# A change to a kernel

A Trainium2 kernel in raw Bass. Each change is traced through the code before it is run; then its result is given, and at the end why.

## The inputs

From the reference program:

~~~python
D_MODEL = 2048
BATCH = 1
SEQ = 256
DEPTH = 1
DEC_BATCH = 8
DEC_SEQ = 8
PAST_LEN = 2048
PAGE_SIZE = 128
E_A = D_MODEL // 2
HA = 4
DA = E_A // HA
CHUNK = 128
HB = 4
E_B = D_MODEL // 2
DV = E_B // HB
DK = DV // 2
K_B = HB * DK
GATE_RANK = 16
GATE_TAU = 16.0
GLA_CHUNK = 16
PLE_DIM = 256
EPS = 1e-6
SPLIT_SIZES = (E_A, E_A, E_A, K_B, K_B, E_B, E_B, GATE_RANK, D_MODEL, D_MODEL)
N_IN = sum(SPLIT_SIZES)
kernel_name = "hybrid_gmlp_gla_gated_merge_step"
_drawn_inputs = setup_inputs
def setup_inputs(seed: int = 0) -> dict:
    key = jax.random.key(seed)
    ks = jax.random.split(key, 20)
    f32 = jnp.float32
    nrm = lambda k, shape, scale: jax.random.normal(k, shape, f32) * scale
    return {
        "x_prompt": nrm(ks[0], (BATCH, SEQ, D_MODEL), 1.0),
        "x_sample": nrm(ks[1], (DEC_BATCH, DEC_SEQ, D_MODEL), 1.0),
        "p_prompt": nrm(ks[2], (DEPTH, BATCH, SEQ, PLE_DIM), 1.0),
        "p_sample": nrm(ks[3], (DEPTH, DEC_BATCH, DEC_SEQ, PLE_DIM), 1.0),
        "state_gla": nrm(ks[4], (DEPTH, DEC_BATCH, HB, DK, DV), 0.5),
        "g_pre": 1.0 + nrm(ks[5], (DEPTH, D_MODEL), 0.05),
        "w_in": nrm(ks[6], (DEPTH, D_MODEL, N_IN), D_MODEL ** -0.5),
        "g_v": 1.0 + nrm(ks[7], (DEPTH, E_A), 0.05),
        "w_s": nrm(ks[8], (DEPTH, HA, CHUNK, CHUNK), CHUNK ** -0.5),
        "b_s": 1.0 + nrm(ks[9], (DEPTH, HA, CHUNK), 0.1),
        "w_a2": nrm(ks[10], (DEPTH, GATE_RANK, K_B), GATE_RANK ** -0.5),
        "b_a": nrm(ks[11], (DEPTH, K_B), 0.1),
        "g_o": 1.0 + nrm(ks[12], (DEPTH, HB, DV), 0.05),
        "w_pa": nrm(ks[13], (DEPTH, E_A, D_MODEL), E_A ** -0.5),
        "w_pb": nrm(ks[14], (DEPTH, E_B, D_MODEL), E_B ** -0.5),
        "w_o": nrm(ks[15], (DEPTH, D_MODEL, D_MODEL), D_MODEL ** -0.5),
        "g_post": 1.0 + nrm(ks[16], (DEPTH, D_MODEL), 0.05),
        "w_pg": nrm(ks[17], (DEPTH, D_MODEL, D_MODEL), D_MODEL ** -0.5),
        "w_pe": nrm(ks[18], (DEPTH, PLE_DIM, D_MODEL), PLE_DIM ** -0.5),
    }
def setup_inputs(seed=0):
    import zlib
    import numpy as np
    out = dict(_drawn_inputs(seed))
    spreads = {}
    factors = {}
    for name, (base, spread) in spreads.items():
        noise = np.random.default_rng([zlib.crc32(name.encode()), seed]).standard_normal(out[name].shape)
        drawn = base * np.exp(spread * noise) if base else spread * noise
        out[name] = __import__('jax').numpy.asarray(drawn.astype(out[name].dtype))
    for name, factor in factors.items():
        out[name] = (out[name] * factor).astype(out[name].dtype)
    return out
~~~

## The kernel

This version passes the check below. Parts that the changes do not touch are left out, as marked.

~~~python
from contextlib import ExitStack, contextmanager
import concourse.bass as bass
import numpy as np
from concourse import mybir
F32, F32R, I32 = mybir.dt.float32, mybir.dt.float32r, mybir.dt.int32
ACT = mybir.ActivationFunctionType
ALU = mybir.AluOpType
P = 128
D = 2048
SEQ, CHUNK = 256, 128
DEC_B, DEC_L = 8, 8
DEC = DEC_B * DEC_L
T = SEQ + DEC
EA = EB = D // 2
HA, HB = 4, 4
WAVE = 4
DV, DK = EB // HB, EB // HB // 2
RANK, TAU, EPS = 16, 16.0, 1e-6
PLE = 256
KX = D // P
KE = EA // P
UK = 8
BLK = 32
NBLK = SEQ // BLK
MID = BLK // 2 - 1
GRP = BLK // DEC_L
# ... lines 27 to 30 left out
S_VA = S_ZB + KE
S_ZA = S_VA + KE
# ... lines 33 to 40 left out
C_ID, C_ONE, C_ATT, C_ATS, C_RESET = 0, P, 2 * P, 3 * P, 3 * P + DEC
C_LOWER = C_RESET + T
C_CONSTS = C_LOWER + 1
class Tally:
    def __init__(self, sem, value=0):
        self.sem, self.base, self.k = sem, value, 0
    @property
    def value(self):
        return self.base + self.k
    def up(self, ins):
        ins.then_inc(self.sem, 1)
        self.k += 1
    def next(self, eng, n=1):
        self.k += n
        eng.wait_ge(self.sem, self.value)
# ... lines 56 to 66 left out
def build(nc, A, O):
    ctx = ExitStack()
    with ctx:
        XC = 8
        XB = KX // XC
        def sem(name):
            return ctx.enter_context(nc.semaphore(name))
        KB = 1024
# ... lines 75 to 78 left out
        def at(name, off, shape, dtype=F32):
            assert off + int(np.prod(shape[1:])) * 4 <= total, name
            return nc.alloc_sbuf_tensor_at(name, shape, dtype, offset=start + off)
        W0, XG0, M0, Y0, X0, C0 = 0, 48 * KB, 88 * KB, 128 * KB, 168 * KB, 188 * KB
        TB = T * 4
# ... lines 84 to 94 left out
        slot = HB * TB
# ... lines 96 to 108 left out
        alr = at("a_lr", M0 + 7 * slot + 2 * KB, [P, T])
        alr_hi = at("a_lr_hi", M0 + 6 * slot, [P, T], F32R)
        alr_hl = at("a_lr_hi_and_lo", M0 + 6 * slot + TB, [P, T], F32R)
        wa_hi = at("w_a2_hi", M0 + 4 * slot, [P, HB * DK], F32R)
        wa_lo = at("w_a2_lo", M0 + 4 * slot + 2 * KB, [P, HB * DK], F32R)
        q_64 = at("q_64", M0 + 7 * slot, [P, HB, 2, 64])
        q_128 = at("q_128", M0 + 7 * slot + 2 * KB, [P, HB, P])
        v_parts = at("v_parts", M0 + 4 * slot, [DEC, 2, EB], F32R)
        k_parts = at("k_parts", M0 + 6 * KB, [DEC, 2, HB * DK], F32R)
        k_ts = at("k_tokens_dec", M0 + 3 * slot, [DEC, HB * DK])
        o_sb = at("o", M0 + 2 * slot, [P, KE, T])
        q_x = at("q_among_zeros", M0 + 7 * slot, [P, HB, DEC_B, BLK])
        oq = at("o_old_states", M0 + 5 * slot + 2 * TB, [P, DEC_B // GRP, DV])
        za_gate = at("za_gate", M0, [P, KE, T])
        va_t = at("va_tokens", Y0 + 28 * KB, [P, 2, EA])
        wb = at("w_s_dec_rows", Y0 + 21 * KB, [P, DEC_L + 1, KE, DEC_L])
        sp_part = at("spatial_dec_part", Y0 + 15 * KB, [P, KE, DEC])
        ws_0 = at("w_s_t_0", M0 + 7 * slot, [P, HA, CHUNK])
# ... lines 127 to 134 stand in the diff
        kx_t = at("k_stacked_rows", Y0 + 8 * KB, [P, DEC_B, DK], F32R)
        v_ts = at("v_tokens_dec", Y0 + 12 * KB, [DEC, EB])
        att_s = at("att_dec", Y0 + 16 * KB, [DEC, HB, DEC])
        st = at("state", Y0 + 17 * KB, [P, KE, DK])
        v_t = at("v_tokens", Y0 + 20 * KB, [P, 2, EB])
        v_hi = at("v_tokens_hi", M0 + 12 * KB, [P, KE, 2, P], F32R)
        v_lo = at("v_tokens_lo", Y0 + 20 * KB, [P, 2, EB], F32R)
        ak = at("att_and_kd", Y0 + 28 * KB, [P, 2, HB, SEQ + DK])
        ak_hi_0 = at("att_and_kd_hi_0", M0, [P, HB, SEQ + DK], F32R)
        ak_hi_1 = [at(f"att_and_kd_hi_1{n}", o, [P, HB // 2, P + DK], F32R) for n, o in enumerate((Y0 + 18 * KB, M0 + 28 * KB))]
        AK_PARTS = ((0, 0, HB, ak_hi_0), (1, 0, HB // 2, ak_hi_1[0]), (1, HB // 2, HB, ak_hi_1[1]))
        ak_lo = at("att_and_kd_lo", Y0 + 28 * KB, [P, 2, HB, SEQ + DK], F32R)
        wr_raw = at("w_alr_raw", Y0 + 23 * KB, [P, KX, BLK])
        wr = at("w_alr_scaled", Y0 + 25 * KB, [P, KX, BLK])
# ... lines 149 to 156 stand in the diff
        x_sb = at("x_sb", X0, [P, KX, T])
        v_sb = at("v_b", X0, [P, KE, T])
        va_sb = at("v_a", X0, [P, KE, T])
        sp_sb = at("spatial", X0, [P, KE, T])
        zb_gate = at("zb_gate", X0 + 10 * KB, [P, KE, T])
        mo_sb = at("mo", X0, [P, KX, T])
        off = C0
        small = {}
        for name, shape in (("params", [P, C_PARAMS]), ("consts", [P, C_CONSTS]), ("w_s_t", [P, HA, CHUNK]),
                            ("b_s_sb", [P, HA, CHUNK]), ("decays", [P, HB, 2 * NBLK + 8]),
                            ("r_tok", [P, T]), ("tmp", [P, 4, T]), ("sig", [P, 2, T]), ("warm", [P, 8])):
            if name == "tmp":
                last_parts = at("last_squares_parts", off + 2 * TB, [P, 2, T], F32R)
            small[name] = at(name, off, shape)
            off += -(-int(np.prod(shape[1:])) * 4 // 32) * 32
        ones_r = at("ones_r", off, [P, P], F32R)
        par, con, wst, bs = (small[n] for n in ("params", "consts", "w_s_t", "b_s_sb"))
        decays, r_tok, tmp, sig = (small[n] for n in ("decays", "r_tok", "tmp", "sig"))
        ident, ones = con[:, C_ID:C_ID + P], con[:, C_ONE:C_ONE + P]
# ... lines 176 to 178 left out
            return x[:, :, SEQ:T].rearrange("p h (b t) -> p b h t", t=DEC_L)
        bank = [ctx.enter_context(nc.psum_tensor(f"bank{b}", [P, 512], F32)) for b in range(8)]
        VT_STEPS = {S_V + 5: (0, 4), S_V + 7: (4, 2), S_ZB: (6, 2), S_ZB + 2: (8, 8), S_ZB + 5: (16, 8), S_ZB + 6: (24, 8)}
        KT_STEPS = {S_ZB + 3: (0, 8), S_ZB + 4: (8, 8)}
# ... lines 183 to 189 stand in the diff
        Q_BANKS = (6, 7, 0, 1)
        NORM_BANK = 3
        x_loaded = [sem(f"x_loaded{c}") for c in range(XC)]
        x_first, w_first = sem("x_first_loaded"), sem("w_first_loaded")
# ... lines 194 to 209 left out
        sq_ready, last_squared = sem("sq_ready"), sem("last_squared")
        o_squared = sem("o_squared")
        sum_done = sem("sum_done")
        var_ready = sem("var_ready")
        r_ready = sem("r_ready")
        r_stored, r_spread = sem("r_heads_stored"), sem("r_o_loaded")
# ... lines 216 to 225 left out
        rows_stored, rows_loaded = sem("rows_stored"), sem("rows_loaded")
        op_done, op_copied = sem("o_and_state_done"), sem("o_and_state_copied")
        vp_hi, vp_lo = sem("v_tokens_rounded"), sem("v_tokens_split")
        ak_rounded, ak_split = sem("att_and_kd_rounded"), sem("att_and_kd_split")
# ... lines 230 to 236 stand in the diff
        wb_loaded, sp_dec_ready = sem("w_s_dec_rows_loaded"), sem("sp_dec_ready")
        samples_gated = sem("samples_gated")
        sp_done, sp_read = sem("sp_done"), sem("sp_read")
        s0_loaded = [sem(f"s0_loaded{b}") for b in range(DEC_B)]
        s0_stored = [sem(f"s0_stored{b}") for b in range(DEC_B)]
        st_stored, cv_stored = sem("st_stored"), sem("cv_stored")
# ... lines 243 to 248 left out
        p_loaded, p_rounded, p_split = sem("p_loaded"), sem("p_rounded"), sem("p_split")
        xr_loaded = [sem(f"xr_loaded{c}") for c in range(4)]
        pe_read, last_kept, last_done = sem("pe_read"), sem("last_kept"), sem("last_done")
# ... lines 252 to 258 stand in the diff
        @block.sync
        def _(sp):
            def load_x(c):
# ... lines 262 to 268 left out
            for k in (2, 3):
                half = slice(WAVE * (k % 2), WAVE * (k % 2) + WAVE)
                sp.dma_start(x_sb[:, k:k + 1, :], A["x_t"][:, k:k + 1, :]).then_inc(x_third if k == 2 else x_loaded[1], 16)
                sp.dma_start(raw[:, 1, half], A["w_units"][1][:, half]).then_inc(w_third if k == 2 else raw_loaded[1], 16)
# ... lines 273 to 278 left out
            for u in range(4, 8):
                sp.wait_ge(lo_ready, u - 3)
                load_unit(u)
                if u == 5:
                    for dst, name in ((con, "consts"), (wa2, "w_a2_rows"), (wst, "w_s_t"), (bs, "b_s_rows")):
                        sp.dma_start(dst[:], A[name]).then_inc(consts_loaded, 16)
            def store_part(part, twin):
                sp.dma_start(v_rows[:, twin, part], v_parts[:, part, :].bitcast(F32)).then_inc(rows_stored, 16)
                sp.dma_start(k_rows[:, part, twin], k_parts[:, part, :].bitcast(F32)).then_inc(rows_stored, 16)
            def load_rows(h):
                rows = slice(BLK * h, BLK * h + BLK)
# ... lines 290 to 316 left out
        def _(act):
            sig_t, m_full_t, out_t = Tally(sig_done), Tally(m_full), Tally(out_ready)
            def copy_o_and_state(i):
                act.wait_ge(op_done, i + 1)
                act.activation(o_sb[:, i, 0:SEQ], bank[OP_BANKS[i]][:, 0:SEQ], ACT.Copy).then_inc(op_copied, 1)
                act.activation(st[:, i, :], bank[OP_BANKS[i]][:, SEQ:SEQ + DK], ACT.Copy).then_inc(op_copied, 1)
            def split_hi(s, i=None, halves=(0, 1)):
                for half in halves:
# ... lines 325 to 329 left out
                    act.activation(whi[:, q], raw[:, q], ACT.Copy).then_inc(hi_ready, 1)
# ... lines 331 to 333 left out
            act.activation(small["warm"][0:1, 1:2], ak[0:1, 1, 0, P:P + 1], ACT.Copy).then_inc(tables_loaded, 1)
            for c in range(XC):
                for k in (2 * c, 2 * c + 1):
# ... lines 337 to 343 left out
                    if k:
                        act.activation(xhi[:, k, :], x_sb[:, k, :], ACT.Copy, scale=col(C_GPRE, k)).then_inc(x_rounded, 1)
                    if k in (0, 2):
                        act.wait_ge(w_third if c else w_first, 16)
                        act.activation(whi[:, c, 0:WAVE], raw[:, c, 0:WAVE], ACT.Copy).then_inc(hi_half, 1)
                    if k in (1, 3):
                        act.wait_ge(raw_loaded[c], 16)
                        act.activation(whi[:, c, WAVE:UK], raw[:, c, WAVE:UK], ACT.Copy).then_inc(hi_ready, 1)
                if c > 1:
# ... lines 353 to 355 left out
                    act.activation(whi[:, c % 4], raw[:, c % 4], ACT.Copy).then_inc(hi_ready, 1)
                act.activation(squares[:, 2 * c:2 * c + 2, :], x_sb[:, 2 * c:2 * c + 2, :], ACT.Square).then_inc(squared, 1)
            def root(n, out, x):
                act.wait_ge(var_ready, n)
                act.activation(out, x, ACT.Sqrt).then_inc(r_ready, 1)
            for s in range(S_K + 2, S_V):
                split_hi(s)
                if s == S_K + 3:
                    act.wait_ge(consts_loaded, 16 * 4)
                    act.wait_ge(sq_ready, 1)
                    act.activation(wa_hi[:], wa2[:], ACT.Copy).then_inc(wa_rounded, 1)
# ... lines 367 to 372 left out
            for t, s in enumerate(range(S_V, S_ZB)):
                split_hi(s)
                if t == 1:
                    act.wait_ge(spans_ready, 4)
                    act.activation(q_dec[:], cum[:], ACT.Exp, scale=1 / TAU).then_inc(exps_ready, 1)
                    act.activation(k_mid[:], q_mid[:], ACT.Exp, scale=-1 / TAU).then_inc(exps_ready, 1)
                if t == 2:
                    act.wait_ge(exps_ready, 2)
                    act.activation(q_mid[:], q_mid[:], ACT.Exp, scale=1 / TAU).then_inc(exps_ready, 1)
                    act.activation(k_dec[:], k_dec[:], ACT.Exp, scale=1 / TAU).then_inc(exps_ready, 1)
# ... lines 383 to 387 left out
            def finish(b):
                act.wait_ge(st_ready, HB * (b + 1))
# ... lines 390 to 399 left out
            for t, s in enumerate(range(S_ZB, S_VA)):
# ... lines 401 to 405 left out
                if t == 0:
                    act.wait_ge(att_done, 1)
                    act.wait_ge(att_masked, 3)
                    for sub in range(2):
                        r0, r1 = 2 * BLK * sub, 2 * BLK * sub + BLK
                        part = bank[6][:, 0:P].rearrange("p (h t) -> p h t", h=HB)
                        for c in range(2):
                            act.activation(ak[r0:r1, c, :, P * c + r1:P * c + r1 + BLK], part[r0 + BLK * c:r1 + BLK * c],
                                           ACT.Copy).then_inc(att_copied, 1)
                    part = bank[7][:, 0:2 * P].rearrange("p (h t) -> p h t", h=HB)
# ... lines 416 to 420 left out
                if t == 2:
                    act.wait_ge(vts_ready, 2 * (P // BLK))
                    act.activation(v_parts[:, 0, :], v_ts[:], ACT.Copy).then_inc(parts_hi, 1)
                    act.wait_ge(kts_ready, 2 * (P // BLK))
                    act.activation(k_parts[:, 0, :], k_ts[:], ACT.Copy).then_inc(parts_hi, 1)
# ... lines 426 to 437 left out
            for c, s in enumerate(range(S_VA, S_ZA)):
                if c == 0:
# ... lines 440 to 444 left out
                    act.wait_ge(op_copied, 2 * KE)
                    act.dma_start(O["st_prompt"].rearrange("i v d -> v i d"), st[:]).then_inc(st_stored, 16)
                split_hi(s)
                if c == 2:
                    act.wait_ge(st_stored, 16)
                    load_s0(4)
                    act.dma_start(wb[:], A["w_s_dec_rows"]).then_inc(wb_loaded, 16)
                if c == 0:
                    act.wait_ge(q_zeroed, 1)
                    for n in range(GRP):
                        act.activation(q_x[:, :, n::GRP, DEC_L * n:DEC_L * n + DEC_L],
                                       q_dec[:, :, SEQ:T].rearrange("p h (b t) -> p h b t", t=DEC_L)[:, :, n::GRP, :],
                                       ACT.Copy).then_inc(q_ready, 1)
                    act.wait_ge(q_ready, GRP)
# ... lines 459 to 464 left out
                    load_s0(7)
                if c >= 2:
                    finish(c - 2)
            for b, s in enumerate(range(S_ZA, S_U)):
# ... lines 469 to 505 stand in the diff
            act.wait_ge(cv_stored, 16)
            for j, s in enumerate(range(S_U, S_GATE)):
                split_hi(s)
                act.wait_ge(y_full, j + 1)
                act.activation(yhi[0][:, j, :], tmp[:, 2 + j % 2, :], ACT.Copy).then_inc(y_rounded, 1)
                act.wait_ge(yb_full, j + 1)
                act.activation(yhi[1][:, j, :], o_sb[:, j, :], ACT.Copy, scale=col(C_GO, j)).then_inc(y_rounded, 1)
            with repeat(act, KX // 2, {sig_t: 4, m_full_t: 2}) as i:
                for b in range(2):
                    for g in range(3):
                        n = 3 * b + g
                        for half in range(2):
                            q = 2 * (n % 2) + half
                            turn = 16 * ((S_GATE + n + 2) // 2 + 1)
                            used = 2 * (S_GATE + n + 2) + half - 3
                            act.wait_ge(raw_loaded[q], 48 * i + turn)
                            act.wait_ge(units_used, 12 * i + used)
                            act.activation(whi[:, q], raw[:, q], ACT.Copy).then_inc(hi_ready, 1)
# ... lines 524 to 526 left out
                        else:
                            m_full_t.next(act)
                            act.activation(mhi[:, 2 * i + b, :], tmp[:, 2, :], ACT.Copy).then_inc(m_rounded, 1)
# ... lines 530 to 536 left out
            act.activation(p_hi[:], p_raw[:], ACT.Copy).then_inc(p_rounded, 1)
# ... lines 538 to 543 left out
            act.activation(tmp[:, 0, :], bank[(S_WO + KX - 1) % 2][:, 0:T], ACT.Square).then_inc(last_squared, 1)
# ... lines 545 to 548 left out
            def round_h(k):
                act.wait_ge(h_full, k + 1)
                act.activation(mhi[:, k, :], h_sb[:, k, :], ACT.Copy).then_inc(h_rounded, 1)
            for n in range(4):
                act.wait_ge(units_used, 2 * S_PE + n + 1)
                for c in range(4 if n < 3 else 3):
                    act.activation(pe_out[:, 4 * n + c, :], bank[PE_BANKS[n][c]][:, 0:T], ACT.Copy).then_inc(pe_read, 1)
                if n == 3:
                    act.activation(last_hi[:], whi[:, 3, UK - PLE // P:UK].bitcast(F32), ACT.Copy).then_inc(last_kept, 1)
# ... lines 558 to 562 left out
                act.activation(whi[:, n], raw[:, n], ACT.Copy).then_inc(hi_ready, 1)
            round_h(6)
            round_h(7)
            for c in range(4, KX // 2):
# ... lines 567 to 569 left out
                act.activation(whi[:, q], raw[:, q], ACT.Copy).then_inc(hi_ready, 1)
# ... lines 571 to 600 left out
        def _(dve):
            own = Tally(dve_own)
# ... lines 603 to 606 left out
            st_t = Tally(st_ready)
            def then(ins):
                own.up(ins)
                dve.wait_ge(dve_own, own.value)
            def low(q, ready, used):
                dve.wait_ge(hi_ready, ready)
                dve.wait_ge(units_used, used)
                dve.tensor_tensor(wlo[:, q], raw[:, q], whi[:, q].bitcast(F32), ALU.subtract).then_inc(lo_ready, 1)
            def split_lo(s, i=None):
                for half in range(2):
                    u = 2 * (s + 2) + half
                    low(2 * (s % 2) + half, *((u + 1, u - 3) if i is None else (4 * i + (u + 1), 4 * i + (u - 3))))
            def sums(s, i=None, by=4):
                dve.wait_ge(units_used, 2 * s + 2 if i is None else by * i + (2 * s + 2))
            def variance(out, src, n):
                then(dve.tensor_scalar(out, src, 1.0 / n, EPS, ALU.mult, ALU.add))
                dve.reciprocal(out, out).then_inc(var_ready, 1)
            dve.wait_ge(par_loaded, 16)
            def add_squares(c):
                dve.wait_ge(squared, c + 1)
                then(dve.tensor_tensor(squares[:, 0:2, :], squares[:, 0:2, :], squares[:, 2 * c:2 * c + 2, :], ALU.add))
# ... lines 628 to 660 left out
            def add_in_parts(parts, total, x, y):
                own.up(dve.tensor_tensor(parts[:, 0, :], x, y, ALU.add))
                then(dve.tensor_tensor(total, x, y, ALU.add))
                return dve.tensor_tensor(parts[:, 1, :], total, parts[:, 0, :].bitcast(F32), ALU.subtract)
            add_in_parts(sq_parts, squares[:, 4, :], squares[:, 0, :], squares[:, 1, :]).then_inc(sq_ready, 1)
            dve.wait_ge(consts_loaded, 16 * 4)
            dve.tensor_copy(ones_r[:], ones).then_inc(ones_set, 1)
# ... lines 668 to 678 left out
            for s in range(S_K + 2, S_V):
# ... lines 680 to 682 left out
                if s == S_K + 3:
                    dve.wait_ge(sum_done, 1)
                    variance(tmp[:, 0, :], bank[5][:, 0:T], D)
                    dve.wait_ge(r_ready, 1)
# ... lines 687 to 689 left out
                    dve.scalar_tensor_tensor(alr_hl[:, :], alr_hi[:, :].bitcast(F32), con[:, C_LOWER:C_LOWER + 1],
                                             alr[:, :], ALU.mult, ALU.add).then_inc(alr_ready, 1)
# ... lines 692 to 700 left out
                if s == S_Q + 2:
# ... lines 702 to 704 left out
                    dve.wait_ge(dve_own, own.value)
                    dve.scalar_tensor_tensor(cum[:], k_dec[:], -1.0, k_dec[:], ALU.mult, ALU.min)\
                       .then_inc(absneg_ready, 1)
                if s == S_Q + 3:
# ... lines 709 to 713 left out
                    dve.wait_ge(dve_own, own.value)
# ... lines 715 to 734 left out
            def gla_inputs(t):
# ... lines 736 to 753 left out
                elif t == 5:
# ... lines 755 to 757 left out
                    dve.wait_ge(dve_own, own.value)
# ... lines 759 to 763 left out
            def k_dec_to_tokens(n):
                ct, pf = n // 4, n % 4
                rows, to = slice(BLK * ct, BLK * ct + BLK), slice(BLK * pf, BLK * pf + BLK)
                dve.transpose(k_ts[rows, :].rearrange("p (h f) -> p h f", f=DK)[:, :, to],
                              k_dec[to, :, SEQ + BLK * ct:SEQ + BLK * ct + BLK]).then_inc(kts_ready, 1)
            def v_dec_to_tokens(n):
                ct, pf = n // 4, n % 4
                rows, to = slice(BLK * ct, BLK * ct + BLK), slice(BLK * pf, BLK * pf + BLK)
                dve.transpose(v_ts[rows, :].rearrange("p (i f) -> p i f", f=P)[:, :, to],
                              v_sb[to, :, SEQ + BLK * ct:SEQ + BLK * ct + BLK]).then_inc(vts_ready, 1)
            def v_to_tokens(n):
                tiles, ct, pf = slice(4 * (n // 16), 4 * (n // 16) + 4), n // 4 % 4, n % 4
                rows, to = slice(BLK * ct, BLK * ct + BLK), slice(BLK * pf, BLK * pf + BLK)
# ... lines 777 to 779 left out
            def some_v_to_tokens(s):
                if s in VT_STEPS:
                    first, n = VT_STEPS[s]
                    dve.wait_ge(acc_read, S_V + 4 if first + n <= 16 else S_V + KE)
                    for m in range(first, first + n):
                        v_to_tokens(m)
            for t, s in enumerate(range(S_V, S_ZB)):
# ... lines 787 to 793 left out
                if t >= 6:
                    dve.wait_ge(dve_own, own.value)
# ... lines 796 to 803 left out
            def k_to_tokens(n):
                ct, pf = n // 4, n % 4
                rows, to = slice(BLK * ct, BLK * ct + BLK), slice(BLK * pf, BLK * pf + BLK)
# ... lines 807 to 809 left out
            for t, s in enumerate(range(S_ZB, S_VA)):
                split_lo(s)
                gate_input(s, t)
                if t == 0:
                    dve.wait_ge(att_zeroed, 3)
                    dve.wait_ge(att_done, 1)
                    for c in range(2):
                        for g in range(4):
                            b0, b1 = BLK * g, BLK * g + BLK
# ... lines 819 to 833 left out
                if s in KT_STEPS:
                    first, n = KT_STEPS[s]
# ... lines 836 to 838 left out
            def new_state(b):
                dve.wait_ge(kv_done, b + 1)
                dve.wait_ge(oq_done, b + 1)
                for h in range(HB):
                    kv = bank[4 + h][:, DV * (b % 2):DV * (b % 2) + DV]
                    st_t.up(dve.scalar_tensor_tensor(s0[b][:, h, :], s0[b][:, h, :],
                                                     decays[:, h, DDEC + b:DDEC + b + 1], kv, ALU.mult, ALU.add))
            def va_to_tokens(n):
                tiles = slice(4 * (n // 16), 4 * (n // 16) + 4)
                pf, ct = n // 4 % 4, n % 4
                rows, to = slice(BLK * pf, BLK * pf + BLK), slice(BLK * ct, BLK * ct + BLK)
                x = va_sb[rows, tiles, 0:SEQ].rearrange("p i (c t) -> p i c t", t=BLK)[:, :, ct::4, :]
                dst = va_t[to, :, :].rearrange("p c (i f) -> p i c f", f=P)
                dve.transpose(dst[:, tiles, :, rows], x).then_inc(vat_ready, 1)
# ... lines 853 to 857 left out
            for c, s in enumerate(range(S_VA, S_ZA)):
                if c >= 2:
                    new_state(c - 2)
                some_to_tokens(c)
                split_lo(s)
                sums(s)
                acc_t.up(dve.tensor_tensor(va_sb[:, c, :], bank[s % 2][:, 0:T], r, ALU.mult))
            cv_s = cv[:].rearrange("p i (b s) -> p i b s", s=DEC_L)
            sum_s = sp_sb[:, :, SEQ:T].rearrange("p i (b t) -> p i b t", t=DEC_L)
            part_s = sp_part[:].rearrange("p i (b t) -> p i b t", t=DEC_L)
            def spatial_dec(positions):
                for n in positions:
                    x = cv_s[:, :, :, n:n + 1].to_broadcast([P, KE, DEC_B, DEC_L - n])
                    w = wb[:, n, :, n:].unsqueeze(2).to_broadcast([P, KE, DEC_B, DEC_L - n])
                    if n == 0:
                        then(dve.tensor_tensor(sum_s, x, w, ALU.mult))
# ... lines 874 to 895 stand in the diff
                if b >= 4:
                    dve.wait_ge(sp_done, b // 2 - 1)
                    for c in range(2):
                        i = 2 * (b - 4) + c
                        h = i // 2
                        dve.scalar_tensor_tensor(sp_sb[:, i, 0:SEQ].rearrange("p (c t) -> p c t", t=CHUNK),
                                                 bank[SP_BANKS[i]][:, 0:SEQ].rearrange("p (c t) -> p c t", t=CHUNK), col(C_GV, i),
                                                 bs[:, h:h + 1, :].to_broadcast([P, 2, CHUNK]), ALU.mult, ALU.add)\
# ... lines 904 to 910 left out
                if b == 6:
                    spatial_dec(range(5, DEC_L))
                    dve.tensor_tensor(sum_s, sum_s, wb[:, DEC_L].unsqueeze(2).to_broadcast([P, KE, DEC_B, DEC_L]), ALU.add)\
# ... lines 914 to 923 left out
            for j, s in enumerate(range(S_U, S_GATE)):
# ... lines 925 to 932 left out
                dve.wait_ge(acc_read, acc_t.value)
                dve.tensor_tensor(tmp[:, 2 + j % 2, :], tmp[:, j % 2, :], za_gate[:, j, :], ALU.mult).then_inc(y_full, 1)
# ... lines 935 to 939 left out
            with repeat(dve, KX // 2, {acc_t: 6, sig_t: 4, own: 2, m_full_t: 2, m_round_t: 2}) as i:
                for b in range(2):
# ... lines 942 to 952 left out
                    dve.wait_ge(acc_read, acc_t.value)
# ... lines 954 to 958 left out
            def wo_sums(s, i=None, j=None):
# ... lines 960 to 963 left out
                if s == S_WO + KX - 1:
                    dve.wait_ge(last_squared, 1)
                    dve.wait_ge(sq_ready, 3)
                    add_in_parts(last_parts, tmp[:, 1, :], tmp[:, 0, :], sig[:, 0, :]).then_inc(sum_last, 1)
# ... lines 968 to 979 left out
            dve.wait_ge(sum_done, 4)
# ... lines 981 to 983 left out
            dve.reciprocal(r_tok[:, :], r_tok[:, :]).then_inc(var_ready, 1)
# ... lines 985 to 988 left out
            def h_add(k):
# ... lines 990 to 992 left out
                dve.tensor_tensor(h_sb[:, k, :], h_sb[:, k, :], mo_sb[:, k, :], ALU.add).then_inc(h_full, 1)
# ... lines 994 to 997 left out
            dve.wait_ge(acc_read, acc_t.value)
            dve.wait_ge(r_ready, 4)
# ... lines 1000 to 1015 left out
            def output(j, b, pe_j=None):
                sig_t.next(dve)
                acc_t.up(dve.tensor_tensor(tmp[:, b, :], sig[:, b, :], pe_out[:, j, :] if pe_j is None else pe_j, ALU.mult))
                dve.wait_ge(acc_read, acc_t.value)
                out_t.up(dve.tensor_tensor(pe_out[:, j, :], tmp[:, b, :], h_sb[:, j, :], ALU.add))
                dve.wait_ge(out_ready, out_t.value)
# ... lines 1022 to 1025 left out
            with repeat(dve, KX // 2 - 3, {sig_t: 2, acc_t: 2, out_t: 2}) as i:
                for b in range(2):
                    split_lo(S_PG + WAVE + b, i)
# ... lines 1029 to 1033 left out
        def _(pool):
            own = Tally(pool_own)
            def then(ins):
                own.up(ins)
                pool.wait_ge(pool_own, own.value)
            for x in (ak[:, 1, :, P:SEQ], ak[:, 0, :, 0:P], att_s[:]):
                pool.memset(x, 0.0).then_inc(att_zeroed, 1)
            pool.wait_ge(consts_loaded, 16 * 4)
            pool.affine_select(out=wst[:], in_=wst[:], compare_op=ALU.is_ge, fill=0.0, base=0,
                               pattern=[[0, HA], [1, CHUNK]], channel_multiplier=-1).then_inc(ws_masked, 1)
            def add_squares(x, first, last):
# ... lines 1045 to 1056 stand in the diff
            def split_v(first, n):
                pool.wait_ge(vp_hi, first // 4 + 1)
                x = v_t[:, :, P * first:P * (first + n)].rearrange("p c (i f) -> p c i f", f=P)
                lo = v_lo[:, :, P * first:P * (first + n)].rearrange("p c (i f) -> p c i f", f=P)
                hi = v_hi[:, first:first + n].rearrange("p i c f -> p c i f")
# ... lines 1062 to 1068 left out
            for t in range(KE):
# ... lines 1070 to 1073 left out
                if t == 0:
                    pool.wait_ge(att_done, 1)
                    pool.memset(q_x[:].bitcast(F32), 0.0).then_inc(q_zeroed, 1)
# ... lines 1077 to 1082 left out
                if t == 5:
                    split_v(0, 4)
                    split_att_and_kd(3, SEQ, SEQ + DK)
            pool.wait_ge(rows_stored, 16 * 8)
# ... lines 1087 to 1105 stand in the diff
                        pool.wait_ge(sp_dec_ready, 1)
                        pool.tensor_tensor(za_gate[:, :, SEQ:T], za_gate[:, :, SEQ:T], sp_sb[:, :, SEQ:T], ALU.mult)\
                            .then_inc(samples_gated, 1)
                    pool.wait_ge(sp_read, 2 * (b - 3))
                    pool.wait_ge(gate_ready, KE + b + 1)
# ... lines 1111 to 1119 stand in the diff
            with repeat(pool, KX - 3, {own: 2}) as i:
                pool.wait_ge(acc_read, i + (S_WO + 2))
                then(pool.tensor_tensor(sig[:, 1, :], mo_sb[:, i + 1, :], mo_sb[:, i + 1, :], ALU.mult))
                then(pool.tensor_tensor(sig[:, 0, :], sig[:, 0, :], sig[:, 1, :], ALU.add))
            pool.wait_ge(acc_read, S_WO + KX - 1)
            then(pool.tensor_tensor(sig[:, 1, :], mo_sb[:, KX - 2, :], mo_sb[:, KX - 2, :], ALU.mult))
            pool.tensor_tensor(sig[:, 0, :], sig[:, 0, :], sig[:, 1, :], ALU.add).then_inc(sq_ready, 1)
        @block.tensor
        def _(pe):
            def product(acc, q, hi, lo, k0, first, last, used=True, wait_k=None):
                for k in range(UK):
# ... lines 1131 to 1133 left out
                    pe.matmul(acc, h, hi[:, k0 + k, :], start=first and k == 0, stop=False)
# ... lines 1135 to 1148 left out
            def sum_parts(acc, parts):
                pe.matmul(acc, ones_r[:], parts[:, 0, :], start=True, stop=False)
                return pe.matmul(acc, ones_r[:], parts[:, 1, :], start=False, stop=True)
            def sum_partitions(acc, x):
                return pe.matmul(acc, ones, x, start=True, stop=True)
# ... lines 1154 to 1194 left out
            pe.wait_ge(sq_ready, 1)
            pe.wait_ge(ones_set, 1)
            sum_parts(bank[5][:, 0:T], sq_parts).then_inc(sum_done, 1)
# ... lines 1198 to 1260 left out
            def sequences(b0):
                for b in (b0, b0 + 1):
                    for h in range(HB):
                        rows = slice(BLK * h, BLK * h + BLK)
                        m = pe.matmul(bank[4 + h][:, DV * (b % 2):DV * (b % 2) + DV], kx_t[rows, b, :], vx_t[rows, b, :],
                                      start=True, stop=True)
                    m.then_inc(kv_done, 1)
# ... lines 1268 to 1283 stand in the diff
                step(s, xhi, xlo)
                if c == 1:
                    pe.wait_ge(rows_loaded, 16 * 2 * HB)
                    pe.wait_ge(vts_ready, 2 * (P // BLK))
                    pe.wait_ge(q_ready, GRP)
                if c % 2:
                    if c > 1:
                        pe.wait_ge(st_ready, HB * (c - 1))
                    sequences(c - 1)
# ... lines 1293 to 1324 stand in the diff
                                          (wst if t else ws_0)[:, i // 2, :], start=True, stop=True)
                    m.then_inc(sp_done, 1)
            for j, s in enumerate(range(S_U, S_GATE)):
                step(s, xhi, xlo)
            with repeat(pe, KX // 2, {}) as i:
                for b in range(2):
# ... lines 1331 to 1335 left out
                    for half in range(2):
                        ready(2 * s + half, i, 12)
                        product(bank[2 + half][:, 0:T], 2 * (s % 2) + half, yhi[half], ylo[half], 0, True, True)
# ... lines 1339 to 1344 left out
            for n in range(4):
# ... lines 1346 to 1348 left out
                for c in range(4 if n < 3 else 3):
                    if n == 0 and c == 3:
                        pe.wait_ge(sum_last, 1)
                        pe.wait_ge(ones_set, 1)
                        sum_parts(bank[NORM_BANK][:, 0:T], last_parts).then_inc(sum_done, 1)
# ... lines 1354 to 1394 left out
def constants():
# ... lines 1396 to 1401 left out
    c[:, C_ATS:C_ATS + DEC] = np.tile((s // DEC_L == t // DEC_L) & (t >= s), (P // DEC, 1))
# ... lines 1403 to 1407 left out
def kernel(**inputs):
# ... lines 1409 to 1418 left out
    at = [0]
    def add(w, c):
# ... lines 1421 to 1423 left out
    def add_wave(w, cols):
        for u in range(KX // 2):
            rows = w[2 * u * P:2 * (u + 1) * P].reshape(2, P, -1)
# ... lines 1427 to 1478 left out
~~~

## The check

Each version is built for the chip and then run in the instruction-level simulator with its race detector on. The run must end, and the outputs must be finite and agree with the reference within bounds. A version can fail by a data race, a semaphore race, a deadlock, NaN or inf, wrong values, a read of memory that it has not written, or a refusal by the build. The simulator fills memory that was never written with NaN and refuses most reads of bytes that still belong to an earlier tile.

## Change 1, to the kernel above

~~~diff
--- before.py
+++ after.py
@@ -127,8 +127,8 @@
         cv = at("v_new", M0 + 7 * slot + 2 * KB, [P, KE, DEC])
         v_sq = at("v_sq", M0 + 5 * slot, [P, T])
         v_sum = at("v_sum", M0 + 5 * slot + TB, [P, T])
-        r_o = at("r_o", M0 + 6 * slot, [P, HB, T])
-        r_heads = at("r_heads", M0 + 5 * slot, [P, T])
+        r_o = at("r_o", M0 + 6 * slot, [P, HB, SEQ])
+        r_heads = at("r_heads", M0 + 39 * KB, [P, SEQ])
         mhi = at("m_hi", M0, [P, KX, T], F32R)
         mlo = at("m_lo", M0 + 20 * KB, [P, KX, T], F32R)
         vx_t = at("v_stacked_rows", Y0, [P, DEC_B, DV], F32R)
@@ -149,8 +149,8 @@
         places = [at(f"state_dec{n}", o, [P, HB, DV]) for n, o in
                   enumerate((M0 + 4 * slot, M0, M0 + 4 * KB, Y0 + 17 * KB, Y0 + 24 * KB, M0 + 6 * slot))]
         s0 = [places[n] for n in (0, 1, 2, 4, 3, 5, 0, 4)]
-        o_sq = at("o_sq", Y0, [P, HB, 2, T])
-        o_sum = at("o_sum", Y0 + 10 * KB, [P, HB, T])
+        o_sq = at("o_sq", M0 + 8 * KB, [P, 2, SEQ])
+        o_sum = at("o_sum", Y0 + 36 * KB, [P, HB, SEQ])
         yhi = [at(n, Y0 + o * KB, [P, KE, T], F32R) for n, o in (("ya_hi", 0), ("yb_hi", 20))]
         ylo = [at(n, Y0 + o * KB, [P, KE, T], F32R) for n, o in (("ya_lo", 10), ("yb_lo", 30))]
         h_sb = at("h", Y0, [P, KX, T])
@@ -183,7 +183,8 @@
         OP_BANKS = (0, 2, 3, 4, 5, 6, 7, 1)
         PE_BANKS = ((4, 5, 6, 7), (0, 1, 2, 3), (4, 5, 6, 7), (0, 1, 2, 3))
         VAT_STEPS = (0, 0, 0, 0, 4, 4, 4, 4, 0, 3, 5, 5, 3)
-        O_NORM = S_ZA + 5
+        R_VA, R_OS = 2 * DEC, 2 * DEC + 2
+        OT_STEPS = {5: (0, 6), 6: (6, 4), 7: (10, 6)}
         D64, D128, DDEC = NBLK, NBLK + 4, NBLK + 5
         PG_BANKS = (4, 5, 6, 7)
         SP_BANKS = (2, 3, 5, 6, 7, 4, 2, 3)
@@ -230,7 +231,8 @@
         q_zeroed, q_ready = sem("q_zeroed"), sem("q_among_zeros_ready")
         oq_done, oq_copied = sem("o_old_states_done"), sem("o_old_states_copied")
         kv_done, st_ready = sem("kv_done"), sem("st_ready")
-        o_done, o_copied = sem("o_done"), sem("o_copied")
+        o_turned, os_squared = sem("o_turned"), sem("o_samples_squared")
+        vs_split = sem("va_squares_split")
         ws_masked = sem("ws_masked")
         va_normed, vat_ready = sem("va_normed"), sem("vat_ready")
         ws_scaled = sem("ws_scaled")
@@ -252,7 +254,7 @@
         sum_last, hn_ready, h_full, h_rounded, h_split = sem("sum_last"), sem("hn_ready"), sem("h_full"), sem("h_rounded"), sem("h_split")
         out_ready, out_stored = sem("out_ready"), sem("out_stored")
         dve_own, act_own, pool_own = sem("dve_own"), sem("act_own"), sem("pool_own")
-        r_rows = nc.dram_tensor("r_rows", (HB, T), F32, kind="Internal").ap()
+        r_rows = nc.dram_tensor("r_rows", (HB, SEQ), F32, kind="Internal").ap()
         v_rows = nc.dram_tensor("v_rows", (DEC_B, 2, 2, DEC_L, EB), F32, kind="Internal").ap()
         k_rows = nc.dram_tensor("k_rows", (DEC_B, 2, 2, DEC_L, HB * DK), F32, kind="Internal").ap()
         block = ctx.enter_context(nc.Block())
@@ -469,37 +471,34 @@
                 if b == 0:
                     act.wait_ge(oq_done, DEC_B)
                     for g in range(2):
-                        act.activation(oq[:, g, :], bank[2 + g][:, 0:DV], ACT.Copy).then_inc(oq_copied, 1)
+                        act.activation(oq[:, g, :], bank[2][:, DV * g:DV * g + DV], ACT.Square, accum_out=small["warm"][:, 4 + g:5 + g])\
+                           .then_inc(os_squared, 1)
                 split_hi(s)
                 if b == 0:
-                    root(2, tmp[:, 2, 0:DEC + 2], tmp[:, 2, 0:DEC + 2])
+                    root(2, r_heads[:, :], r_heads[:, :])
+                    root(3, tmp[:, 3, DEC:2 * DEC + 4], tmp[:, 3, DEC:2 * DEC + 4])
                     act.wait_ge(ws_masked, 1)
-                    act.wait_ge(r_ready, 2)
+                    act.wait_ge(os_squared, 2)
+                    act.wait_ge(r_ready, 3)
                     for n, dst in enumerate((ws_0, wst)):
-                        act.activation(dst[:], wst[:], ACT.Copy, scale=tmp[:, 2, DEC + n:DEC + n + 1]).then_inc(ws_scaled, 1)
+                        act.activation(dst[:], wst[:], ACT.Copy, scale=tmp[:, 3, R_VA + n:R_VA + n + 1]).then_inc(ws_scaled, 1)
+                    for g in range(2):
+                        act.activation(oq[:, g, :], bank[2][:, DV * g:DV * g + DV], ACT.Copy, scale=tmp[:, 3, R_OS + g:R_OS + g + 1])\
+                           .then_inc(oq_copied, 1)
+                    act.dma_start(r_rows, r_heads[0:P:BLK, :]).then_inc(r_stored, 16)
                 sigmoid(s)
                 if b == 0:
                     finish(6)
-                if b == 1:
-                    act.wait_ge(o_done, 1)
-                    part = bank[3][:, :].rearrange("p (i g h t) -> p i h g t", i=2, g=2, h=HB)
-                    for i in range(2):
-                        act.activation(o_sb[:, i::2, SEQ:T].rearrange("p h (g t) -> p h g t", g=2), part[:, i],
-                                       ACT.Copy).then_inc(o_copied, 1)
                 if b == 1:
                     finish(7)
                 if b == 2:
                     act.wait_ge(va_normed, 1)
                     act.dma_start(O["cv"].rearrange("i p t -> p i t"), cv[:]).then_inc(cv_stored, 16)
-                if s == O_NORM:
-                    root(3, r_heads[:, :], r_heads[:, :])
-                    act.wait_ge(r_ready, 3)
-                    act.dma_start(r_rows, r_heads[0:P:BLK, :]).then_inc(r_stored, 16)
-                if s == O_NORM + 1:
+                if b == 6:
                     act.wait_ge(r_stored, 16)
                     act.wait_ge(s0_stored[5], 16)
                     act.dma_start(r_o[:].rearrange("p h t -> p (h t)"), r_rows.rearrange("h t -> (h t)").unsqueeze(0)
-                                  .to_broadcast([P, HB * T])).then_inc(r_spread, 16)
+                                  .to_broadcast([P, HB * SEQ])).then_inc(r_spread, 16)
             act.wait_ge(st_stored, 16)
             for b in range(DEC_B):
                 act.wait_ge(s0_stored[b], 16)
@@ -874,22 +873,47 @@
                     else:
                         then(dve.tensor_tensor(part_s[:, :, :, n:], x, w, ALU.mult))
                         then(dve.tensor_tensor(sum_s[:, :, :, n:], sum_s[:, :, :, n:], part_s[:, :, :, n:], ALU.add))
+            def norm_columns():
+                own.up(dve.tensor_scalar(tmp[:, 2, :], bank[3][:, 0:T], 1.0 / EA, EPS, ALU.mult, ALU.add))
+                dve.wait_ge(os_squared, 2)
+                then(dve.tensor_scalar(small["warm"][:, 4:6], small["warm"][:, 4:6], 1.0 / DV, EPS, ALU.mult, ALU.add))
+                for ct in range(P // BLK):
+                    rows = slice(BLK * ct, BLK * ct + BLK)
+                    own.up(dve.transpose(tmp[rows, 3, 0:2 * BLK].rearrange("p (c j) -> p c j", c=2),
+                                         tmp[rows, 2, 0:SEQ].rearrange("p (c q t) -> p c q t", c=2, t=BLK)[:, :, ct, :]))
+                dve.reciprocal(tmp[:, 3, DEC:2 * DEC], tmp[:, 2, SEQ:T])
+                dve.wait_ge(dve_own, own.value)
+                dve.reciprocal(tmp[:, 3, R_VA:R_VA + 2], tmp[:, 3, 0:2 * BLK:BLK])
+                dve.reciprocal(tmp[:, 3, R_OS:R_OS + 2], small["warm"][:, 4:6]).then_inc(var_ready, 1)
+            def o_to_features(n):
+                h, q = n // 4, n % 4
+                rows, to = slice(BLK * h, BLK * h + BLK), slice(BLK * q, BLK * q + BLK)
+                dve.transpose(o_sb[to, 2 * h:2 * h + 2, SEQ:T].rearrange("p i (g t) -> p i g t", t=BLK),
+                              oq[rows, :, :].rearrange("p g (i q f) -> p i g q f", i=2, f=BLK)[:, :, :, q, :]).then_inc(o_turned, 1)
             for b, s in enumerate(range(S_ZA, S_U)):
+                if b == 0:
+                    dve.wait_ge(sum_done, 2)
+                    variance(r_heads[:, :], bank[3][:, 0:SEQ], DV)
                 if b < 2:
                     new_state(DEC_B - 2 + b)
+                if b == 0:
+                    dve.wait_ge(sq_ready, 2)
+                    add_in_parts(last_parts, v_sum[:, :], v_sum[:, :], v_sq[:, :]).then_inc(vs_split, 1)
                 if b < 5:
                     some_to_tokens(KE + b)
                 split_lo(s)
                 if b == 0:
-                    dve.wait_ge(sum_done, 2)
-                    variance(tmp[:, 2, 0:DEC + 2], bank[2][:, 0:DEC + 2], EA)
+                    dve.wait_ge(sum_done, 3)
+                    norm_columns()
                 gate_input(s, KE + b)
-                if s == O_NORM:
-                    dve.wait_ge(sum_done, 3)
-                    variance(r_heads[:, :], bank[4][:, 0:T], DV)
+                if b in OT_STEPS:
+                    first, n = OT_STEPS[b]
+                    dve.wait_ge(oq_copied, 2)
+                    for m in range(first, first + n):
+                        o_to_features(m)
                 if b == 1:
-                    dve.wait_ge(r_ready, 2)
-                    then(dve.tensor_tensor(cv[:], va_sb[:, :, SEQ:T], tmp[:, 2, 0:DEC].unsqueeze(1).to_broadcast([P, KE, DEC]),
+                    dve.wait_ge(r_ready, 3)
+                    then(dve.tensor_tensor(cv[:], va_sb[:, :, SEQ:T], tmp[:, 3, DEC:2 * DEC].unsqueeze(1).to_broadcast([P, KE, DEC]),
                                            ALU.mult))
                     dve.tensor_tensor(cv[:], cv[:], par[:, C_GV:C_GV + KE].unsqueeze(2).to_broadcast([P, KE, DEC]), ALU.mult)\
                        .then_inc(va_normed, 1)
@@ -1045,12 +1069,12 @@
                 if first:
                     then(pool.tensor_tensor(v_sum[:, :], x, x, ALU.mult))
                 else:
-                    then(pool.tensor_tensor(v_sq[:, :], x, x, ALU.mult))
-                    add = pool.tensor_tensor(v_sum[:, :], v_sum[:, :], v_sq[:, :], ALU.add)
+                    square = pool.tensor_tensor(v_sq[:, :], x, x, ALU.mult)
                     if last:
-                        add.then_inc(sq_ready, 1)
+                        square.then_inc(sq_ready, 1)
                     else:
-                        then(add)
+                        then(square)
+                        then(pool.tensor_tensor(v_sum[:, :], v_sum[:, :], v_sq[:, :], ALU.add))
             def gate(n, out):
                 pool.wait_ge(sig_done, n + 1)
                 pool.tensor_tensor(out, tmp[:, n % 2, :], sig[:, n % 2, :], ALU.mult).then_inc(gate_ready, 1)
@@ -1087,19 +1111,18 @@
             for c in range(KE):
                 pool.wait_ge(acc_read, S_VA + c + 1)
                 add_squares(va_sb[:, c, :], c == 0, c == KE - 1)
+                if 2 <= c < 2 + HB:
+                    h = c - 2
+                    pool.wait_ge(op_copied, 2 * KE)
+                    if h:
+                        pool.wait_ge(o_squared, h)
+                    o_h = o_sb[:, 2 * h:2 * h + 2, 0:SEQ]
+                    then(pool.tensor_tensor(o_sq[:], o_h, o_h, ALU.mult))
+                    pool.tensor_tensor(o_sum[:, h, :], o_sq[:, 0, :], o_sq[:, 1, :], ALU.add).then_inc(o_squared, 1)
             for b in (1, 2):
                 pool.wait_ge(s0_stored[b], 16)
             for b in range(KE):
                 gate(KE + b, za_gate[:, b, :])
-                if b == 1:
-                    pool.wait_ge(o_copied, 2)
-                    pool.wait_ge(st_stored, 16)
-                if 1 <= b <= 2:
-                    for h in (2 * b - 2, 2 * b - 1):
-                        o_h = o_sb[:, 2 * h:2 * h + 2, :]
-                        then(pool.tensor_tensor(o_sq[:, h], o_h, o_h, ALU.mult))
-                        add = pool.tensor_tensor(o_sum[:, h, :], o_sq[:, h, 0, :], o_sq[:, h, 1, :], ALU.add)
-                        add.then_inc(o_squared, 1)
                 if b >= 4:
                     if b == KE - 1:
                         pool.wait_ge(gate_ready, 2 * KE)
@@ -1111,9 +1134,10 @@
                     for i in (2 * b - 8, 2 * b - 7):
                         pool.tensor_tensor(za_gate[:, i, 0:SEQ], za_gate[:, i, 0:SEQ], sp_sb[:, i, 0:SEQ], ALU.mult)\
                             .then_inc(branch_gated, 1)
+            pool.wait_ge(o_turned, HB * (P // BLK))
             for j in range(KE):
                 pool.wait_ge(r_spread, 16)
-                then(pool.tensor_tensor(o_sb[:, j, :], o_sb[:, j, :], r_o[:, j // 2, :], ALU.mult))
+                then(pool.tensor_tensor(o_sb[:, j, 0:SEQ], o_sb[:, j, 0:SEQ], r_o[:, j // 2, :], ALU.mult))
                 pool.tensor_tensor(o_sb[:, j, :], o_sb[:, j, :], zb_gate[:, j, :], ALU.mult).then_inc(yb_full, 1)
             pool.wait_ge(acc_read, S_WO + 1)
             then(pool.tensor_tensor(sig[:, 0, :], mo_sb[:, 0, :], mo_sb[:, 0, :], ALU.mult))
@@ -1268,16 +1292,21 @@
                 if b0 == 0:
                     for g in range(2):
                         for h in range(HB):
-                            pe.matmul(bank[2 + g][BLK * h:BLK * h + BLK, 0:DV],
+                            pe.matmul(bank[2][BLK * h:BLK * h + BLK, DV * g:DV * g + DV],
                                       att_s[BLK * g:BLK * g + BLK, h, BLK * g:BLK * g + BLK],
                                       v_ts[BLK * g:BLK * g + BLK, DV * h:DV * h + DV], start=True, stop=False,
                                       skip_group_check=True)
                 for b in (b0, b0 + 1):
                     pe.wait_ge(s0_loaded[b], 16)
                     for h in range(HB):
-                        m = pe.matmul(bank[2 + b // GRP][BLK * h:BLK * h + BLK, 0:DV], q_x[:, h, b, :],
+                        m = pe.matmul(bank[2][BLK * h:BLK * h + BLK, DV * (b // GRP):DV * (b // GRP) + DV], q_x[:, h, b, :],
                                       s0[b][:, h, :], start=False, stop=b % GRP == GRP - 1, skip_group_check=True)
                     m.then_inc(oq_done, 1)
+                if b0 == DEC_B - 2:
+                    pe.wait_ge(o_squared, HB)
+                    for h in range(HB):
+                        m = pe.matmul(bank[3][BLK * h:BLK * h + BLK, 0:SEQ], ones[:, 0:BLK], o_sum[:, h, :], start=True, stop=True)
+                    m.then_inc(sum_done, 1)
             for c, s in enumerate(range(S_VA, S_ZA)):
                 if c < 2:
                     pe.wait_ge(op_copied, 2 * KE if c else 2)
@@ -1293,32 +1322,17 @@
             for b, s in enumerate(range(S_ZA, S_U)):
                 step(s, xhi, xlo)
                 if b == 0:
-                    pe.wait_ge(sq_ready, 2)
-                    pe.wait_ge(oq_copied, 2)
-                    sum_partitions(bank[2][:, 0:DEC], v_sum[:, SEQ:T])
-                    for t in range(2):
-                        m = pe.matmul(bank[2][:, DEC + t:DEC + t + 1], v_sum[:, P * t:P * t + P], ones[:, 0:1], start=True,
-                                      stop=True)
-                    m.then_inc(sum_done, 1)
-                    for i in range(2):
-                        for g in range(2):
-                            m = pe.transpose(bank[3][:, P * (2 * i + g):P * (2 * i + g) + P], oq[:, g, P * i:P * i + P], ident)
-                    m.then_inc(o_done, 1)
-                if b == 4:
-                    pe.wait_ge(o_squared, HB)
-                    pe.wait_ge(st_ready, HB * DEC_B)
-                    for h in range(HB):
-                        m = pe.matmul(bank[4][BLK * h:BLK * h + BLK, 0:T], ones[:, 0:BLK], o_sum[:, h, :], start=True,
-                                      stop=True)
-                    m.then_inc(sum_done, 1)
+                    pe.wait_ge(vs_split, 1)
+                    pe.wait_ge(var_ready, 2)
+                    sum_parts(bank[3][:, 0:T], last_parts).then_inc(sum_done, 1)
                 if b in (4, 6):
                     if b == 4:
+                        pe.wait_ge(st_ready, HB * DEC_B)
+                        pe.wait_ge(oq_copied, 2)
                         pe.wait_ge(vat_ready, sum(VAT_STEPS))
                         pe.wait_ge(ws_scaled, 2)
-                        pe.wait_ge(o_copied, 2)
                     else:
                         pe.wait_ge(sp_read, 2)
-                        pe.wait_ge(var_ready, 3)
                     for i in range(2 * (b - 4), 2 * (b - 4) + 4):
                         for t in range(2):
                             m = pe.matmul(bank[SP_BANKS[i]][:, P * t:P * t + P], va_t[:, t, P * i:P * i + P],
~~~

### Trace

1. Hunks in order.
- `r_o` shrinks to `[P, HB, SEQ]`; `r_heads` moves to `M0 + 39 KB`, `[P, SEQ]`.
- `o_sq` moves to `M0 + 8 KB` as one `[P, 2, SEQ]` buffer; `o_sum` moves to `Y0 + 36 KB`.
- `O_NORM` goes; `R_VA = 128`, `R_OS = 130` and `OT_STEPS` arrive.
- `o_done`, `o_copied` go; `o_turned`, `os_squared`, `vs_split` arrive.
- `r_rows` shrinks to `(HB, SEQ)`.
- ScalarE: squares `bank[2]` halves with `accum_out` into `warm[:, 4:6]`, two roots at b = 0, scaled copy into `oq`, `r_rows` store at b = 0, spread at b = 6.
- VectorE: `norm_columns`, `o_to_features`, variance from `bank[3]`, `add_in_parts(last_parts, v_sum, v_sum, v_sq)`.
- GpSimd `add_squares`: the last add moves to VectorE.
- GpSimd: squares of `o_sb` move into the `S_VA` loop, c = 2..5.
- GpSimd: waits `o_turned`, scales only `0:SEQ` by `r_o`.
- TensorE `sequences`: both sample groups go into `bank[2]`, columns `DV * g`; head sums go to `bank[3]`.
- TensorE `S_ZA` loop: `sum_parts(bank[3])` replaces the sums and transposes; waits change.

2. Sizes. T = 320, TB = 1280 bytes, slot = 5120, DV = 256. Two groups of 256 fp32 columns fill `bank[2]` exactly: 512 columns, 2 KiB.

3. The start matmuls in `sequences(0)`. The line is `pe.matmul(bank[2][BLK * h:BLK * h + BLK, DV * g:DV * g + DV], ..., start=True, stop=False, skip_group_check=True)`, with g the outer loop. Trip g = 0, h = 0 writes partitions 0..31, columns 0..255. Trips h = 1, 2, 3 write quadrants 1, 2, 3, same columns. Trip g = 1, h = 0 writes partitions 0..31, columns 256..511, again with `start=True`. The last trip, g = 1, h = 3, writes partitions 96..127, columns 256..511. Before the change g = 1 went to `bank[3]`.

4. Does the second start disturb the first group? The Trainium skill, "PSUM — Partial Sum Buffer", states that a first matmul clears the written-bits of the whole 2 KiB bank on each quadrant it writes, whichever columns it writes, and leaves the data. It also states that two groups open in one bank and quadrant cannot both use it: the earlier group's next matmul overwrites its partial sum, with no error. TensorE matmuls complete in program order by the same page. After the eight start matmuls, bits are set on columns 256..511 and clear on columns 0..255, in all four quadrants. The data `att_s · v_ts` for g = 0 still lies there.

5. The accumulating matmuls. `pe.matmul(bank[2][BLK * h:..., DV * (b // GRP):...], q_x[:, h, b, :], s0[b][:, h, :], start=False, ...)` with GRP = 4. For b = 0 the columns are 0..255 and the bits are clear, so each of the four matmuls overwrites 32 partitions by 256 columns and sets the bits. `q_x[:, h, 0, :]` is zero except for token columns 0..7, so rows 0..7 of the quadrant receive `q · s0[0]` and rows 8..31 receive zero. Trips b = 1, 2, 3 add onto that. Trips b = 4..7 add onto columns 256..511, whose bits stayed set, and are right. Sample sequences 0..3 lose the attention term within the chunk, in every head. The loss is finite, happens on every schedule, and reaches the sample output through `oq`, `o_sb`, `yhi[1]`. Eight tokens of unit-scale attention are not small beside the old-state term, so the bounds will not absorb it.

6. Would the build refuse it? Both matmul lines carry `skip_group_check=True`, which by its name switches off the group check. Operands: GpSimd touches no PSUM in the new lines; the new VectorE `tensor_scalar` ops take one PSUM input; the transposes are SBUF to SBUF in 32 by 32 blocks; `last_parts` is `F32R` as `sum_parts` needs. No printed line gives a refusal.

7. One further hazard in `bank[2]`: `att_s[BLK * g:...]` starts at partition 0 for g = 0 and 32 for g = 1, so two row tiles now write one bank and quadrant with no wait between. The same page counts that as a collision when the writes overlap in time. Three matmuls (g = 0, h = 1..3) lie between the two writes to quadrant 0. This fault is possible, not certain.

8. `bank[3]` chain. Head sums wait `o_squared >= 4` and raise `sum_done` to 2. VectorE waits 2, reads, raises `var_ready` to 2. TensorE waits `var_ready >= 2` and `vs_split` before `sum_parts`, giving `sum_done` 3. `norm_columns` reads the bank, `var_ready` becomes 3, `root(3)` follows, then `oq_copied`. TensorE waits `oq_copied >= 2` at b = 4 before writing `SP_BANKS` 2 and 3. That wait closes both banks.

9. Deadlock? GpSimd at c = 2..5 needs `acc_read >= S_VA + 6` at most and `op_copied`; TensorE waits `o_squared` only after step c = 7. `oq_done` reaches 8 before that wait. VectorE needs `sq_ready >= 2` from GpSimd c = 7, which needs only VectorE's own earlier `acc_read`. `o_turned` totals 6 + 4 + 6 = 16 = `HB * (P // BLK)`. No cycle appears.

10. Bytes. `r_heads` spans `M0 + 39936..40960`, ending at `Y0`. It overlaps `q_x` (35840..39936) nowhere, and `cv` spans 37888..39936, so they touch only at the edge. `q_128` spans 37888..39936 as well. `o_sum` spans `Y0 + 36..40 KB`, over the tail of `ak` (28..40 KB), above `va_t` (28..36 KB); `op_copied >= 16` precedes its first write. `o_sq` spans `M0 + 8192..10240`, between `places[2]` (ends 8192) and `o_sb` (starts 10240); earlier tenants are `k_parts`, covered by `rows_stored`, and `k_mid`-era tensors whose offsets are left out. `o_sq` reuse across h waits `o_squared >= h`.

11. `tmp[:, 2:4]` is `last_parts`. VectorE writes it, TensorE reads it, and `norm_columns` overwrites `tmp[:, 2, :]` and `tmp[:, 3, 0:132]` only after `sum_done >= 3`. In `add_in_parts` the first add reads `v_sum` and the second writes it in place with no wait between, a same-engine write after read. The warning in the Trainium skill, "VectorE: DVE Perf Modes", concerns read after write; whether the detector reports this pair, the Trainium skill does not say. The two reciprocals without increments complete ahead of the last one on a strict FIFO queue, and ScalarE waits `var_ready >= 3`.

12. ScalarE rewrites `oq` after `os_squared >= 2` and `r_ready >= 3`, which closes the write after write. `warm[:, 4:6]` is written by `accum_out` before VectorE reads it. The `r_rows` store follows `r_ready >= 3`. The spread into `r_o` still waits `s0_stored[5]`. `o_to_features` writes `o_sb[:, :, SEQ:T]` after `oq_copied`, and GpSimd reads it after `o_turned`. The dropped `pool.wait_ge(st_stored, 16)` guarded `o_sum` over `st` at `Y0 + 17 KB`, which no longer overlaps.

13. Weighing. The cleared bits of steps 4 and 5 are certain on every schedule, and the simulator follows those bits. The row-tile collision of step 7 and the in-place add of step 11 are possible race reports, ranked below. The forecast is a run that ends with finite but wrong sample outputs for sequences 0..3.

Verdict before the run: it gives wrong values (chance of passing: 6 in 100).

### Result

The version failed with a data race.

~~~text
PsumBankConflict: PSUM bank conflict (core 0): PE WRITE(bank2) and the earlier PE WRITE(bank2) both use PSUM bank 2, partitions 0-31, and nothing orders them: the earlier instruction is PE instruction #1400 and engine PE is only synchronized with PE instructions through #1343. PSUM collision: two Tensor Engine matmuls from different row tiles (stationary operands at SBUF partitions 0 and 32, tiling mode 32x32) write the same PSUM bank quadrant (partitions 0-31 and 0-31) without ordering. The PE array runs different row tiles of one tiling mode concurrently; on trn2 this is NRT error 1004 (PSUM_COLLISION) at 4 or more fp32 columns per matmul and silently wrong sums at 1-2 columns.
Prior Instruction I-4050 :  PE Matmult out=[dt.float32@bank2_set:[[512, 32], [1, 256]]] in=[dt.float32@v_tokens_dec_100_set:[[1024, 32], [1, 256]], dt.float32@att_dec_101_set:[[256, 32], [1, 32]]] start_tensor_calc=True stop_tensor_calc=False tile_size=(32, 32) tile_position=(0, 0) 
Current Instruction I-4054 :  PE Matmult out=[dt.float32@bank2_set+256:[[512, 32], [1, 256]]] in=[dt.float32@v_tokens_dec_100_set+32768:[[1024, 32], [1, 256]], dt.float32@att_dec_101_set+8224:[[256, 32], [1, 32]]] start_tensor_calc=True stop_tensor_calc=False tile_size=(32, 32) tile_position=(32, 0) 
~~~

## Trying a fix

Step 7 found it: I-4050 (g = 0, row tile 0) and I-4054 (g = 1, row tile 32) write `bank[2]`, partitions 0-31, unordered. A repair needs one row tile for both groups; steps 4 and 5 also demand only one start per quadrant.

~~~diff
--- before.py
+++ after.py
@@ -1294,6 +1294,6 @@
                         for h in range(HB):
                             pe.matmul(bank[2][BLK * h:BLK * h + BLK, DV * g:DV * g + DV],
-                                      att_s[BLK * g:BLK * g + BLK, h, BLK * g:BLK * g + BLK],
-                                      v_ts[BLK * g:BLK * g + BLK, DV * h:DV * h + DV], start=True, stop=False,
+                                      att_s[:, h, BLK * g:BLK * g + BLK],
+                                      v_ts[:, DV * h:DV * h + DV], start=g == 0, stop=False,
                                       skip_group_check=True)
                 for b in (b0, b0 + 1):
~~~

Both groups now contract all 64 rows from partition 0, so their writes keep queue order. The added rows of `att_s` are zero by its memset or by the `C_ATS` mask, and `vts_ready` covers all of `v_ts`. Only g = 0 clears bits; g = 1 overwrites clear columns and keeps the first group's bits. Remaining risks are the 64-row tile shape, a left-out write to `att_s`, and a later fault that the first one hid; none appears likely. Chance of passing: 80 in 100.

The patched version passed the check.

The run confirms that the collision is gone and the outputs agree; the patched version was not run on a chip. The patch cures the fault: the merge into `bank[2]` stays, both groups share one row tile, and a single start per quadrant keeps the first group's bits. Half of each contraction now multiplies zeros. No run tested the `start=g == 0` part alone. The try asked for more than the rules do: a semaphore wait between the writes or separate banks would also end the collision, and a second start in a quadrant does harm only while the first group still has matmuls to add. That the added rows of `att_s` are zero rests partly on left-out lines. The `kx_t` matmuls keep one row tile per bank and need no mending.

## Why change 1 failed

The rule comes from the Trainium skill, "PSUM — Partial Sum Buffer": different row tiles must not write one bank and quadrant together, and software must synchronise them; queue order is no separation. From 4 fp32 columns up, these writes raise the collision error, so a chip is exposed too (not run). Before the change, `bank[2 + g]` gave each row tile a bank of its own.

The trace in hindsight. Step 7 named the pair and the rule, then discounted it: "This fault is possible, not certain." It assumed that the intervening matmuls might separate the writes. The printed double loop holds no wait, so the pair is unordered on every schedule, and a detector that asks for ordering reports it whatever the timing.

Step 13 then ranked wrong values first. The collision arises at the fifth start matmul, before the accumulating matmuls and long before any output comparison.

Steps 4 and 5 hold by the skill page, though their wrong values were not run: the patch mended both faults at once. Step 11's in-place add is kept in the patched version, which passed, so the detector does not report that pair. The byte ranges of step 10 and the count 16 of step 9 recount correctly. Step 12 is false about the dropped `pool.wait_ge(st_stored, 16)`: the old `o_sum` spanned `Y0 + 10..15 KB` and the old `o_sq` `Y0 + 0..10 KB`, so neither overlapped `st` at `Y0 + 17..21 KB`. Step 6 is wrong on one operand, without effect: the new `tensor_scalar` on `warm[:, 4:6]` takes no PSUM input.

To carry over. When matmuls are merged into one PSUM bank, compare the start partitions of their operands: different row tiles of one tiling mode writing one bank and quadrant need a semaphore wait or an explicit drain, separate banks or quadrants, or operands moved to one row tile, and matmuls in between do not order them. An unordered pair is reported during the run, ahead of any wrong-value fault.
